# A change to a kernel

A Trainium2 kernel in raw Bass. Each change is traced through the code before it is run; then its result is given, and at the end why.

## The inputs

From the reference program:

~~~python
D_MODEL = 1024
BATCH = 1
SEQ = 512
DEPTH = 2
CHUNK = 64
N_META = 16
EPS = 1e-6
NEG = -1e30
D_FF = 2816
MIX_A = D_MODEL // 2
CONV_W = 3
B_HEADS = 8
B_KV_HEADS = 2
B_GROUP = B_HEADS // B_KV_HEADS
B_HEAD_DIM = 64
WINDOW = 128
WINDOW_CHUNKS = WINDOW // CHUNK
N_BUCKETS = 32
MAX_DIST = 128
POOL_WIDTH = D_MODEL // 2
POOL_GROUPS = 4
POOL_GROUP_DIM = POOL_WIDTH // POOL_GROUPS
POOL_WINDOWS = (2, 4, 8, 16)
M_HEADS = 4
M_HEAD_DIM = 128
M_WIDTH = M_HEADS * M_HEAD_DIM
N_EVEN = (DEPTH + 1) // 2
N_ODD = DEPTH // 2
EV_IN = 3 * MIX_A + B_HEADS * B_HEAD_DIM + 2 * B_KV_HEADS * B_HEAD_DIM
EV_CAT = MIX_A + B_HEADS * B_HEAD_DIM
OD_IN = POOL_WIDTH + 4 * M_WIDTH + 2 * M_HEADS
OD_CAT = POOL_WIDTH + M_WIDTH
kernel_name = 'hybrid_conv_swa_pool_mlstm_macaron'
_drawn_inputs = setup_inputs
def setup_inputs(seed: int = 0) -> dict:
    key = jax.random.key(seed)
    ks = jax.random.split(key, 17)
    f32 = jnp.float32
    def nrm(k, shape, s):
        return jax.random.normal(k, shape, f32) * s
    x = nrm(ks[0], (BATCH, SEQ, D_MODEL), 1.0)
    meta_tokens = nrm(ks[1], (N_META, D_MODEL), 1.0)
    rel_bias = nrm(ks[2], (N_BUCKETS, B_HEADS), 0.3)
    norm_gains = 1.0 + nrm(ks[3], (DEPTH, 3, D_MODEL), 0.02)
    final_norm = 1.0 + nrm(ks[4], (D_MODEL,), 0.02)
    ffn_w_gate = nrm(ks[5], (DEPTH, 2, D_MODEL, D_FF), D_MODEL ** -0.5)
    ffn_w_up = nrm(ks[6], (DEPTH, 2, D_MODEL, D_FF), D_MODEL ** -0.5)
    ffn_w_down = nrm(ks[7], (DEPTH, 2, D_FF, D_MODEL), D_FF ** -0.5)
    ev_w_in = nrm(ks[8], (N_EVEN, D_MODEL, EV_IN), D_MODEL ** -0.5)
    ev_conv_w = nrm(ks[9], (N_EVEN, CONV_W, MIX_A), CONV_W ** -0.5)
    ev_sinks = nrm(ks[10], (N_EVEN, B_HEADS), 0.5)
    ev_w_out = nrm(ks[11], (N_EVEN, EV_CAT, D_MODEL), EV_CAT ** -0.5)
    od_w_in = nrm(ks[12], (N_ODD, D_MODEL, OD_IN), D_MODEL ** -0.5)
    f_bias = jnp.broadcast_to(jnp.linspace(3.0, 6.0, M_HEADS, dtype=f32), (N_ODD, M_HEADS))
    od_b_gates = jnp.concatenate([jnp.zeros((N_ODD, M_HEADS), f32), f_bias], axis=-1) \
        + nrm(ks[13], (N_ODD, 2 * M_HEADS), 0.1)
    od_pool_w = nrm(ks[14], (N_ODD, POOL_GROUPS, POOL_GROUP_DIM, POOL_GROUP_DIM), POOL_GROUP_DIM ** -0.5)
    od_pool_scale = 0.5 + nrm(ks[15], (N_ODD, POOL_WIDTH), 0.05)
    od_w_out = nrm(ks[16], (N_ODD, OD_CAT, D_MODEL), OD_CAT ** -0.5)
    return {'x': x, 'meta_tokens': meta_tokens, 'rel_bias': rel_bias, 'norm_gains': norm_gains,
            'final_norm': final_norm, 'ffn_w_gate': ffn_w_gate, 'ffn_w_up': ffn_w_up, 'ffn_w_down': ffn_w_down,
            'ev_w_in': ev_w_in, 'ev_conv_w': ev_conv_w, 'ev_sinks': ev_sinks, 'ev_w_out': ev_w_out,
            'od_w_in': od_w_in, 'od_b_gates': od_b_gates, 'od_pool_w': od_pool_w,
            'od_pool_scale': od_pool_scale, 'od_w_out': od_w_out}
def setup_inputs(seed=0):
    import zlib
    import numpy as np
    out = dict(_drawn_inputs(seed))
    spreads = {}
    factors = {'final_norm': 2.871, 'ev_sinks': 8.0, 'od_pool_scale': 3.196}
    for name, (base, spread) in spreads.items():
        noise = np.random.default_rng([zlib.crc32(name.encode()), seed]).standard_normal(out[name].shape)
        drawn = base * np.exp(spread * noise) if base else spread * noise
        out[name] = __import__('jax').numpy.asarray(drawn.astype(out[name].dtype))
    for name, factor in factors.items():
        out[name] = (out[name] * factor).astype(out[name].dtype)
    return out
~~~

## The kernel

This version passes the check below. Parts that the changes do not touch are left out, as marked.

~~~python
import concourse.bass as bass
from concourse import mybir
from contextlib import ExitStack
F32 = mybir.dt.float32
F32R = mybir.dt.float32r
ALU = mybir.AluOpType
ACT = mybir.ActivationFunctionType
AX = mybir.AxisListType
P = 128
D_MODEL = 1024
D_FF = 2816
N_META = 16
# ... lines 13 to 16 left out
KT = D_MODEL // P
FT = D_FF // P
HALF = L // 2
BACK = 256
FRONT = L - BACK
# ... lines 22 to 125 left out
ENDS = ((N_META, N_META + BACK), (N_META + BACK, L))
# ... lines 127 to 135 left out
def trunk(nc, x_dram, gains, w_gu, w_dn, ev_in, ev_out, od_in, od_out, conv_w, sinks, rel_bias, gate_b, pool_w,
          pool_scale, ident_in, onehot_in, causal_in, sel_in, out):
    table_dram = nc.dram_tensor("bias_table", [P, 8, TABLE], F32, kind="Internal").ap()
    with ExitStack() as ctx:
# ... lines 140 to 152 left out
        rms = sb("rms", [P, L])
        gate = sb("gate", [P, L])
        ss = sb("ss", [P, L])
# ... lines 156 to 160 left out
        up = sb("up", [P, L])
# ... lines 162 to 168 left out
        ones = sb("ones", [P, P])
        ident = sb("ident", [P, P])
# ... lines 171 to 176 left out
        eps_sb = sb("eps_sb", [P, 1])
# ... lines 178 to 255 left out
        gates, f_abs, gates_low = sq, ss, up
        pool_u, pool_d = gate, (up[:, :], spare[:, 2, 0:L])
        o_sig, y_mem = ss, sq
        psum = ctx.enter_context(nc.psum_tensor("psum", [P, 8, 512], F32))
# ... lines 260 to 271 left out
        stat_done, root_ready, rms_ready = sem("stat_done"), sem("root_ready"), sem("rms_ready")
        silu_ready, hh_ready, hl_ready = sem("silu_ready"), sem("hh_ready"), sem("hl_ready")
        end_done, end_x, x_gained = sem("end_done"), sem("end_x"), sem("x_gained")
        out_ready, final_pool, rms_copied = sem("out_ready"), sem("final_pool"), sem("rms_copied")
# ... lines 276 to 279 left out
        probs_ready, pt_done, pt_ready = sem("probs_ready"), sem("pt_done"), sem("pt_ready")
        pv_done, at_h, at_l = sem("pv_done"), sem("at_h"), sem("at_l")
        z_ready, conv_ready, cv_h, cv_l = sem("z_ready"), sem("conv_ready"), sem("cv_h"), sem("cv_l")
        gates_ready, softplus_ready, rows_ready, rowexp_ready = sem("gates_ready"), sem("softplus_ready"), sem("rows_ready"), sem("rowexp_ready")
        cols_done, cols_ready = sem("cols_done"), sem("cols_ready")
        rows_zero, rows_high, rows_low, sel_ready = sem("rows_zero"), sem("rows_high"), sem("rows_low"), sem("sel_ready")
        tok_done, tok_ready, kw_ready = sem("tok_done"), sem("tok_ready"), sem("kw_ready")
        spread_done, darg_ready, decay_ready, qw_ready = sem("spread_done"), sem("darg_ready"), sem("decay_ready"), sem("qw_ready")
        h_turned, v_ones, vmeta_ready, kv_done = sem("h_turned"), sem("v_ones"), sem("vmeta_ready"), sem("kv_done")
        sd_ready, state_ready, num_done, outcome, h_ready = sem("sd_ready"), sem("state_ready"), sem("num_done"), sem("outcome"), sem("h_ready")
        pool_ready, pool_done, po_h, po_l = sem("pool_ready"), sem("pool_done"), sem("po_h"), sem("po_l")
        sig_ready, yd_ready, yd_h, yd_l = sem("sig_ready"), sem("yd_ready"), sem("yd_h"), sem("yd_l")
        a11_high, s3_high, s2_high = sem("a11_high"), sem("s3_high"), sem("s2_high")
        s1_high, s4_high, a22_high = sem("s1_high"), sem("s4_high"), sem("a22_high")
        s3_sum, s1_sum, s2_sum, s4_sum = sem("s3_sum"), sem("s1_sum"), sem("s2_sum"), sem("s4_sum")
        a11_low, s3_low, s2_low = sem("a11_low"), sem("s3_low"), sem("s2_low")
        s1_low, s4_low, a22_low = sem("s1_low"), sem("s4_low"), sem("a22_low")
        p1_done, p2_done, p3_done, p4_done = sem("p1_done"), sem("p2_done"), sem("p3_done"), sem("p4_done")
        p5_done, p6_done, p7_done = sem("p5_done"), sem("p6_done"), sem("p7_done")
        p1_copied, u_copied, p7_out, u_out = sem("p1_copied"), sem("u_copied"), sem("p7_out"), sem("u_out")
        c22_out, a_out, c21_out, b_scaled, b_up = sem("c22_out"), sem("a_out"), sem("c21_out"), sem("b_scaled"), sem("b_up")
        silu_a, silu_b, high_a, high_b = sem("silu_a"), sem("silu_b"), sem("high_a"), sem("high_b")
        xg_ready, t1_ready, t2_ready, t_ready = sem("xg_ready"), sem("t1_ready"), sem("t2_ready"), sem("t_ready")
        first_high, others_high, t1_negative = sem("first_high"), sem("others_high"), sem("t1_negative")
        form_ready, first_ready, u_added = sem("form_ready"), sem("first_ready"), sem("u_added")
        down_front, down_back, down_scaled = sem("down_front"), sem("down_back"), sem("down_scaled")
        table_kept = sem("table_kept")
        a12_split, b21_split = sem("a12_split"), sem("b21_split")
# ... lines 308 to 313 stand in the diff
            return (ap2d[:, N_META:L] if real else ap2d[:, 0:L]).rearrange("p (h t) -> p h t", h=2)
        def width(real):
            return BACK if real else HALF
        def std_product(f):
            return up2 if f == STD_F - 1 else up[:, :]
        def acc(slot, real=False):
            return psum[:, 2 * slot, 0:SEQ] if real else psum[:, 2 * slot:2 * slot + 2, 0:HALF]
        def parts(slot, real=False):
            if real:
                return [(psum[:, 2 * slot, 0:SEQ], slice(N_META, L))]
            return [(psum[:, 2 * slot + j, 0:HALF], slice(HALF * j, HALF * (j + 1))) for j in range(2)]
        def front(slot):
            return psum[:, 2 * slot, 0:FRONT]
        def back(slot, part):
            return psum[:, 2 * slot + 1, BACK * part:BACK * (part + 1)]
        def f32(ap):
            return ap.bitcast(F32)
        def ss_part(part):
            return ss_parts[:, part, :]
        def gain(v, m):
            return g_sb[:, bass.ds(KT * v + m, 1)]
        def a12_in(g):
            return first_12 if leads(g) else high_12
        def raw_quarter(kind, g):
            return raw[:, raw_slot(kind, g), :]
        def real_from(name):
            return name == "od_out" or name[:4] == "ffn3"
        def store(queue, first, count, a, b):
# ... lines 342 to 344 left out
        def _(sp):
# ... lines 346 to 398 left out
            for dst, src in ((ident[:, :], ident_in), (sink_sb[:, :], sinks), (conv_sb[:, :], conv_w),
# ... lines 400 to 443 left out
            a, b = ENDS[0]
            sp.wait_ge(out_ready, 4)
# ... lines 446 to 448 left out
            sp.wait_ge(out_ready, 6)
            store(sp, 6, 2, a, b)
            a, b = ENDS[1]
            for first, count, ready in ((0, 2, 2), (2, 2, 4), (6, 2, 6)):
                sp.wait_ge(out_ready, 6 + ready)
# ... lines 454 to 456 left out
        def _(act):
# ... lines 458 to 473 left out
            def warm(function):
# ... lines 475 to 477 left out
                act.activation(root_warm[:, at:at + 1], ones[:, 0:1], function)
# ... lines 479 to 533 left out
            def split_x(v, m, to):
                act.activation(to[:, m, 0, :], x[:, m, :], ACT.Copy, scale=gain(v, m)).then_inc(xh_ready, 1)
            def gained(v, m, real):
                at = B11 if m < 4 else B21
                act.activation(ff[:, at:at + 2, m % 4, 0:width(real)], halves(x[:, m, :], real), ACT.Copy,
                               scale=gain(v, m)).then_inc(xg_ready, 1)
            def first_forms(q, j, real):
# ... lines 541 to 543 left out
                act.activation(ff[:, T2, j, 0:w], ff[:, T1, j, 0:w], ACT.Copy, scale=-1.0).then_inc(t1_negative, 1)
# ... lines 545 to 555 left out
            def high_sum(v):
                act.wait_ge(ss_ready, KT * (v + 1))
                act.activation(ss_part(0), ss[:, :], ACT.Copy).then_inc(ss_high, 1)
            def root(v, real=False):
                act.wait_ge(stat_done, v + 1)
                act.activation(two(rms[:, :], real), acc(3, real), ACT.Sqrt, scale=1.0 / D_MODEL,
                               bias=eps_sb[:, 0:1]).then_inc(root_ready, 1)
            def pair_root(v, real):
                act.wait_ge(stat_done, v + 1)
                for h in range(2):
                    last = act.activation(halves(rms, real)[:, h, :], psum[:, 4 * h + 3, 0:width(real)], ACT.Sqrt,
                                          scale=1.0 / D_MODEL, bias=eps_sb[:, 0:1])
                last.then_inc(root_ready, 1)
# ... lines 569 to 579 left out
            def p7_copy(n, real):
                to = halves((up2 if n % 2 else gate2), real)[:, 1, :]
                act.wait_ge(p7_done, n + 1)
                act.activation(to, psum[:, 4 * (n % 2) + 3, 0:width(real)], ACT.Copy, scale=-1.0).then_inc(p7_out, 1)
            def u_negative(n, real):
                to = halves((up2 if n % 2 else gate2), real)[:, 0, :]
                act.wait_ge(p6_done, n + 1)
                act.activation(to, psum[:, 4 * (n % 2) + 2, 0:width(real)], ACT.Copy, scale=-1.0).then_inc(u_out, 1)
            def hidden_high(g, real, b):
# ... lines 589 to 593 left out
                else:
                    act.wait_ge(a_out, 2 * g + 2)
                    act.activation(hs[:, k, 0, lo:L], up[:, lo:L], ACT.Copy).then_inc(high_a, 1)
            def groups(q, p):
# ... lines 598 to 601 left out
                for g in range(first, end):
# ... lines 603 to 647 left out
                    act.activation(gate[:, lo:L], gate[:, lo:L], ACT.Silu).then_inc(silu_a, 1)
# ... lines 649 to 669 left out
            def down(q, p):
# ... lines 671 to 676 left out
                if last:
                    warm(ACT.Sqrt)
                for i in range(KT):
# ... lines 680 to 683 left out
                    if x_next and i == 7:
                        warm(ACT.Sqrt)
                    if not real:
                        act.wait_ge(chunk_done, n + 2 * i + 2)
                        act.wait_ge(acc_free, t + i)
                        act.activation(spare[:, 2, 0:BACK], back(i % 4, 1), ACT.Copy).then_inc(down_back, 1)
# ... lines 690 to 697 left out
                    elif last and i < KT - 1:
# ... lines 699 to 701 left out
                        act.activation(xm, xm, ACT.Copy, scale=gain(6, i)).then_inc(x_gained, 1)
# ... lines 703 to 722 left out
            def out_tiles(name, q):
                n, t, g, real = CHUNK[name], TILE[name], GROUP[q, 0][0], real_from(name)
                for i in range(KT):
                    if i == 7:
                        warm(ACT.Sqrt)
# ... lines 728 to 760 left out
            warm(ACT.Sqrt)
            act.wait_ge(ss_zero, 1)
            for m in range(KT):
                if m >= 2:
                    act.wait_ge(ss_ready, m - 1)
                act.activation((sq, up)[m % 2][:, :], x[:, m, :], ACT.Square).then_inc(sq_ready, 1)
            high_sum(0)
            act.activation(sq[0:8, 0:TABLE], table[:, :], ACT.Copy).then_inc(table_kept, 1)
            def std_silu(f):
                act.wait_ge(acc_free, 2 * f + 1)
                act.activation(gate[:, :], gate[:, :], ACT.Silu).then_inc(silu_ready, 1)
# ... lines 772 to 831 left out
            def exponents(i):
# ... lines 833 to 836 left out
                for e in range(nh):
                    row_p = probs[0:nq, i % 3, e * nk:(e + 1) * nk]
                    act.activation(row_p, row_p, ACT.Exp, bias=top[0:nq, i % 3, e:e + 1],
# ... lines 840 to 879 left out
            for s in range(OD_TILES):
                next_high(CHUNK["od_in"] + s)
                if s == 1:
# ... lines 883 to 887 left out
                    act.activation(f, f, ACT.Exp, scale=-1.0).then_inc(act_step, 1)
                    act.wait_ge(act_step, 2)
                    act.activation(f, f, ACT.Ln, bias=1.0).then_inc(softplus_ready, 1)
                if s == 5:
                    act.wait_ge(rows_ready, 1)
                    for c in range(MC):
                        t0 = N_META + P * c
                        last = act.activation(r_w[:, t0:t0 + P], r_m[:, t0:t0 + P], ACT.Exp, scale=-1.0,
                                              bias=m_prev[:, c + 1:c + 2])
                        if c < MC - 1:
                            act.activation(r_ws[:, t0:t0 + P], r_a[:, t0:t0 + P], ACT.Exp, bias=neg_end[:, c + 1:c + 2])
                    act.activation(r_ws[:, 0:N_META], r_a[:, 0:N_META], ACT.Exp, bias=neg_end[:, 0:1])
                    last.then_inc(act_step, 1)
                    act.activation(r_b[:, N_META:L], r_b[:, N_META:L], ACT.Exp, scale=-1.0).then_inc(rowexp_ready, 1)
                    act.wait_ge(rows_zero, 1)
                    act.activation(row_parts[0:MH, 0, :], r_m[:, N_META:L], ACT.Copy, scale=-1.0)
# ... lines 904 to 914 left out
                    act.activation(v_tok[:, 0:4, 0:P], psum[:, 7, :].rearrange("p (c d) -> p c d", c=4), ACT.Copy).then_inc(tok_ready, 1)
                if s in D_SLOT:
                    h = D_SLOT.index(s)
                    act.wait_ge(h_turned, h + 1)
                    act.activation(h_mem[:, h, :], psum[:, 4, :], ACT.Copy).then_inc(outcome, 1)
                if s in A2_SLOT:
                    h = A2_SLOT.index(s)
                    act.wait_ge(spread_done, h + 1)
                    act.activation(v_tok[0:N_META, 4, 0:P], psum[0:N_META, 7, 0:P], ACT.Copy).then_inc(vmeta_ready, 1)
                    act.wait_ge(darg_ready, h + 1)
                    act.activation(decay[:, :, :], decay[:, :, :], ACT.Exp).then_inc(decay_ready, 1)
                if s in POOL_SLOT:
                    g = POOL_SLOT.index(s)
                    act.wait_ge(pool_done, g + 1)
                    act.activation(hs[:, g, 0, N_META:L], psum[:, POOL_BANK[g], :], ACT.Copy,
                                   scale=pools_sb[:, g:g + 1]).then_inc(po_h, 1)
                if s >= 17:
                    h = s - 17
                    act.wait_ge(acc_free, TILE["od_in"] + s + 1)
                    act.activation(o_sig[:, N_META:L], o_sig[:, N_META:L], ACT.Sigmoid).then_inc(sig_ready, 1)
                    act.wait_ge(yd_ready, h + 1)
                    act.activation(hs[:, 4 + h, 0, N_META:L], y_mem[:, N_META:L], ACT.Copy).then_inc(yd_h, 1)
            out_tiles("od_out", 3)
            groups(3, 0)
            down(3, 0)
            groups(3, 1)
            down(3, 1)
            for h, (a, b) in enumerate(ENDS):
# ... lines 943 to 952 stand in the diff
        def _(pool):
            steps = [0]
            def link(ins):
                steps[0] += 1
                ins.then_inc(pool_step, 1)
                pool.wait_ge(pool_step, steps[0])
            def clear_ss(v):
                if v:
                    pool.wait_ge(stat_done, v)
                pool.memset(ss[:, :], 0.0).then_inc(ss_zero, 1)
                pool.wait_ge(ss_zero, v + 1)
            clear_ss(0)
            clear_ss(1)
            pool.memset(zbuf[:, 0:2], 0.0).then_inc(pool_step, 1)
            steps[0] += 1
            pool.wait_ge(pool_step, steps[0])
            for s in range(EV_TILES):
                if s == 4:
                    pool.wait_ge(acc_free, TILE["ev_in"] + 5)
                    for b in range(1, 4):
                        t0 = N_META + HD * (2 * b - 1)
                        pool.tensor_copy(k_band[:, b - 1, 0:N_META], kT[:, 0:N_META])
                        last = pool.tensor_copy(k_band[:, b - 1, N_META:KEYS], kT[:, t0:t0 + 3 * HD])
                    last.then_inc(band_ready, 1)
                if s == 5:
                    pool.wait_ge(acc_free, TILE["ev_in"] + 6)
                    for b in range(1, 4):
                        t0 = N_META + HD * (2 * b - 1)
# ... lines 981 to 990 left out
            for s in range(OD_TILES):
                if s == 0:
                    pool.wait_ge(chunk_done, CHUNK["od_in"])
                    pool.memset(v_tok[:, :, P:P + 1], 1.0).then_inc(v_ones, 1)
                    pool.memset(f32(row_parts[:, :, :]), 0.0).then_inc(rows_zero, 1)
                if s in A2_SLOT:
                    h = A2_SLOT.index(s)
                    pool.wait_ge(cols_ready, 3)
                    pool.wait_ge(tok_ready, 3 * h + 2)
                    for c in range(3):
                        pool.tensor_scalar(k_w[:, c, :], k_tok[:, c, :], cols[:, 4 + c, h:h + 1], None, ALU.mult)
                    pool.tensor_scalar(k_w[0:N_META, 3, :], k_tok[0:N_META, 3, :], cols[0:N_META, 7, h:h + 1],
                                       None, ALU.mult).then_inc(kw_ready, 1)
                if OD_ORDER[s][0] == "p":
                    g = OD_ORDER[s][1]
                    w = POOL_WINDOWS[g]
                    pool.wait_ge(acc_free, TILE["od_in"] + s + 1)
                    src, lo = pool_u[:, :], 1
                    for r in range(g + 1):
                        dst = spare[:, r % 2, 0:L]
                        link(pool.tensor_tensor(dst[:, lo:L], src[:, lo:L], src[:, lo - (1 << r):L - (1 << r)], ALU.add))
                        src, lo = dst, lo + (2 << r)
                    if g >= 2:
                        pool.wait_ge(pool_done, g - 1)
                    d = pool_d[g % 2]
                    link(pool.tensor_scalar(d[:, N_META:L], src[:, N_META:L], 1.0 / w, None, ALU.mult))
                    pool.tensor_tensor(d[:, N_META:L], d[:, N_META:L], pool_u[:, N_META:L],
                                       ALU.subtract).then_inc(pool_ready, 1)
            pool.wait_ge(yd_l, 4)
            clear_ss(5)
# ... lines 1021 to 1027 stand in the diff
        def _(dve):
            steps = [0]
            def link(ins):
                steps[0] += 1
                ins.then_inc(dve_step, 1)
                dve.wait_ge(dve_step, steps[0])
            def low(n):
                slot = n % RING
                dve.wait_ge(wh_ready, n + 1)
                w = chunk_cols(n)
                dve.tensor_tensor(wl[:, slot, 0:w], raw[:, slot, 0:w], f32(wh[:, slot, 0:w]), ALU.subtract).then_inc(wl_ready, 1)
            def low_gates(n):
                slot = n % RING
                dve.wait_ge(wh_ready, n + 1)
                beside = wh[:, slot, :].rearrange("p (k c) -> p k c", k=KT)
                source = raw[:, slot, :].rearrange("p (k c) -> p k c", k=KT)
                dve.tensor_tensor(beside[:, :, 64:100], source[:, :, 0:36], f32(beside[:, :, 0:36]),
                                  ALU.subtract).then_inc(wl_ready, 1)
            def next_low(n):
                if n + RING == CHUNK["od_in"]:
                    low_gates(n + RING)
                elif n + RING < CHUNKS:
                    low(n + RING)
            def low_a11(g):
                dve.wait_ge(a11_high, g + 1)
                dve.tensor_tensor(wl[:, 4, :], raw_quarter("a11", g), f32(wh[:, 4, :]), ALU.subtract).then_inc(a11_low, 1)
            def sum_s3(g):
                dve.wait_ge(raw_in[raw_slot("a11", g)], RAW_COUNT["a11", g])
# ... lines 1056 to 1119 left out
            def add_square(v, i, real=False):
                lo = N_META if real else 0
                dve.wait_ge(sq_ready, i + (KT * v + 1))
                dve.tensor_tensor(ss[:, lo:L], ss[:, lo:L], sq[:, lo:L], ALU.add).then_inc(ss_ready, 1)
                dve.wait_ge(ss_ready, i + (KT * v + 1))
            def low_sum(v):
                dve.wait_ge(ss_high, SPLIT[v] + 1)
                dve.tensor_tensor(ss_part(1), ss[:, :], f32(ss_part(0)), ALU.subtract).then_inc(ss_low, 1)
# ... lines 1128 to 1166 left out
            def norm(v, real=False):
                dve.wait_ge(root_ready, v + 1)
                lo = N_META if real else 0
                dve.reciprocal(rms[:, lo:L], rms[:, lo:L]).then_inc(rms_ready, 1)
                dve.wait_ge(rms_ready, v + 1)
            def scaled(dst, slot, real=False):
                return dve.tensor_tensor(dst, acc(slot, real), two(rms[:, :], real), ALU.mult)
# ... lines 1174 to 1178 left out
            def down_residual(m, slot):
                downs[0] += 1
                dve.scalar_tensor_tensor(out=gate[:, 0:FRONT], in0=front(slot), scalar=0.5, in1=rms[:, 0:FRONT],
                                         op0=ALU.mult, op1=ALU.mult)
                dve.wait_ge(down_back, downs[0])
                dve.tensor_tensor(gate[:, FRONT:L], back(slot, 0), spare[:, 2, 0:BACK], ALU.add).then_inc(down_front, 1)
                dve.wait_ge(down_front, downs[0])
                dve.scalar_tensor_tensor(out=gate[:, FRONT:L], in0=gate[:, FRONT:L], scalar=0.5, in1=rms[:, FRONT:L],
                                         op0=ALU.mult, op1=ALU.mult).then_inc(down_scaled, 1)
                dve.wait_ge(down_scaled, downs[0])
                return dve.tensor_tensor(x[:, m, :], x[:, m, :], gate[:, :], ALU.add)
            def real_residual(m, slot):
                downs[0] += 1
                dve.scalar_tensor_tensor(out=gate[:, N_META:L], in0=acc(slot, True), scalar=0.5, in1=rms[:, N_META:L],
                                         op0=ALU.mult, op1=ALU.mult).then_inc(down_scaled, 1)
                dve.wait_ge(down_scaled, downs[0])
                return dve.tensor_tensor(x[:, m, N_META:L], x[:, m, N_META:L], gate[:, N_META:L], ALU.add)
            def rows_a(base, real):
                return psum[:, base:base + 2, 0:width(real)]
            def c22(n, real):
# ... lines 1199 to 1201 left out
                if leads(g):
                    u = halves((up2 if n % 2 else gate2), real)[:, 0, :]
                    bank = psum[:, 4 * (n % 2) + 1, 0:width(real)]
# ... lines 1205 to 1207 left out
                    dve.tensor_tensor(bank, bank, u, ALU.subtract).then_inc(u_added, 1)
# ... lines 1209 to 1217 left out
            def gate_a_out(g, real):
                dve.wait_ge(p3_done, 2 * g + 1)
                dve.tensor_tensor(halves(gate, real), rows_a(0, real), halves(rms, real), ALU.mult).then_inc(a_out, 1)
            def up_a_out(g, real):
                dve.wait_ge(p3_done, 2 * g + 2)
                dve.wait_ge(silu_a, g + 1)
                dve.tensor_tensor(halves(up, real), rows_a(4, real), halves(gate, real), ALU.mult).then_inc(a_out, 1)
            def gate_b_scale(g, real):
                lo = N_META if real else 0
                dve.wait_ge(c21_out, 2 * g + 1)
                dve.tensor_tensor(gate2[:, lo:L], gate2[:, lo:L], rms[:, lo:L], ALU.mult).then_inc(b_scaled, 1)
# ... lines 1229 to 1233 left out
            def hidden_low(g, real, b):
# ... lines 1235 to 1239 left out
                else:
                    dve.wait_ge(high_a, g + 1)
                    source = up
# ... lines 1243 to 1391 left out
            def std_gate(f):
                dve.wait_ge(chunk_done, 2 * f + 1)
                scaled(two(gate[:, :]), 2 * f % 4).then_inc(acc_free, 1)
            def std_up(f):
                dve.wait_ge(chunk_done, 2 * f + 2)
                dve.wait_ge(silu_ready, f + 1)
                dve.tensor_tensor(two(std_product(f)), acc((2 * f + 1) % 4), two(gate[:, :]), ALU.mult).then_inc(acc_free, 1)
# ... lines 1399 to 1401 left out
            dve.memset(eps_sb[:, :], EPS)
            dve.memset(ones[:, :], 1.0).then_inc(ones_set, 1)
            dve.wait_ge(ones_set, 1)
            dve.tensor_copy(ones_r[:, :], ones[:, :]).then_inc(ones_set, 1)
# ... lines 1406 to 1417 left out
            for m in range(KT):
                dve.wait_ge(sq_ready, m + 1)
                dve.tensor_tensor(ss[:, :], ss[:, :], (sq, up)[m % 2][:, :], ALU.add).then_inc(ss_ready, 1)
# ... lines 1421 to 1478 left out
            def softmax_scores(i):
# ... lines 1480 to 1482 left out
                if b is not None:
                    scores = psum[:, 4:6, :].rearrange("p b (h k) -> p (b h) k", h=2)[:, :, 0:nk]
                    bias = (bias_0 if b == 0 else bias_n)[:, 4 * hh_i:4 * hh_i + 4, :]
# ... lines 1486 to 1498 left out
                else:
                    dve.scalar_tensor_tensor(out=pr, in0=scores, scalar=HD ** -0.5, in1=bias, op0=ALU.mult,
                                             op1=ALU.add).then_inc(s_used, 1)
                dve.wait_ge(s_used, i + 1)
                link(dve.tensor_reduce(tp, pr, AX.X, ALU.max))
                link(dve.tensor_tensor(tp, tp, sk, ALU.max))
                link(dve.tensor_scalar(tp, tp, -1.0, None, ALU.mult))
                dve.tensor_tensor(sink_e[0:nq, i % 3, 0:nh], sk, tp, ALU.add).then_inc(top_ready, 1)
            def softmax_probs(i):
# ... lines 1508 to 1512 left out
                link(dve.tensor_tensor(tt, tt, sink_e[0:nq, i % 3, 0:nh], ALU.add))
                link(dve.reciprocal(tt, tt))
# ... lines 1515 to 1528 left out
            def conv_taps(j):
                dve.wait_ge(z_ready, j + 1)
                y = conv_x[:, :]
                link(dve.tensor_scalar(y, zbuf[:, 0:L], conv_sb[:, 3 * j:3 * j + 1], None, ALU.mult))
                for tap in (1, 2):
                    link(dve.scalar_tensor_tensor(out=y, in0=zbuf[:, tap:tap + L], scalar=conv_sb[:, 3 * j + tap:3 * j + tap + 1],
# ... lines 1535 to 1544 left out
            for s in range(EV_TILES):
# ... lines 1546 to 1560 left out
                if s == 4:
                    dve.wait_ge(bias_in, 48)
                    for e in range(8):
                        dve.tensor_scalar(bias_n[:, e, 0:N_META], ones[:, 0:N_META], rb_far[:, e:e + 1], None, ALU.mult)
                    dve.memset(bias_n[0:HD, :, KEYS - HD:KEYS], NEG)
                    dve.memset(bias_n[HD:P, :, N_META:N_META + HD], NEG)
                    link(dve.memset(bias_0[0:HD, :, N_META + HD:N_META + P], NEG))
# ... lines 1568 to 1579 left out
            def gate_biases():
                link(dve.scalar_tensor_tensor(out=gates[0:36, :], in0=gates[0:36, :], scalar=gateb_sb[0:36, 0:1],
                                              in1=gates_low[0:36, :], op0=ALU.add, op1=ALU.add))
                dve.tensor_scalar(m_prev[:, 0:1], ones[0:MH, 0:1], 0.0, None, ALU.mult).then_inc(gates_ready, 1)
            gate_spans = [(0, N_META)] + [(N_META + P * c, P) for c in range(MC)]
            def forget_sums():
                dve.wait_ge(softplus_ready, 1)
                link(dve.scalar_tensor_tensor(out=r_m[:, :], in0=gates[32:36, :], scalar=0.0, in1=f_abs[32:36, :],
                                              op0=ALU.min, op1=ALU.subtract))
                for t0, w in gate_spans:
                    last = dve.tensor_tensor_scan(r_b[:, t0:t0 + w], ones[0:MH, 0:w], r_m[:, t0:t0 + w], 0.0, ALU.mult, ALU.add)
                link(last)
                link(dve.tensor_tensor(r_a, gates[0:MH, :], r_b[:, :], ALU.subtract))
            def running_max(first, end_span):
                for c in range(first, end_span):
                    t0, w = gate_spans[c]
                    link(dve.tensor_tensor_scan(r_m[:, t0:t0 + w], r_a[:, t0:t0 + w], r_a[:, t0:t0 + w],
# ... lines 1597 to 1599 left out
                    link(dve.tensor_tensor(m_prev[:, c + 1:c + 2], r_b[:, end:end + 1], r_m[:, end:end + 1], ALU.add))
# ... lines 1601 to 1613 left out
            def scores_and_states(h):
# ... lines 1615 to 1620 left out
                kv = [psum[:, bank, at:at + P + 1] for bank in (6, 7) for at in (0, 256)]
                link(dve.tensor_copy(state[:, 0, :], kv[0]))
                for c in range(1, MC):
                    ins = dve.scalar_tensor_tensor(out=state[:, c, :], in0=state[:, c - 1, :], scalar=dec[:, c - 1:c],
                                                   in1=kv[c], op0=ALU.mult, op1=ALU.add)
                    if c < MC - 1:
                        link(ins)
                ins.then_inc(state_ready, 1)
            def memory_out(h):
                dve.wait_ge(outcome, 2 * h + 1)
                link(dve.tensor_tensor(den[:, :], den[:, :], cols[:, 8:8 + MC, h], ALU.max))
                link(dve.reciprocal(den[:, :], den[:, :]))
# ... lines 1633 to 1638 left out
            for s in range(OD_TILES):
# ... lines 1640 to 1643 left out
                if s == 0:
                    dve.tensor_tensor(two(gates_low[0:36, :]), psum[64:100, 2 * slot:2 * slot + 2, 0:HALF],
                                      two(rms[64:100, :]), ALU.mult)
                    dve.tensor_tensor(two(gates[0:36, :]), psum[0:36, 2 * slot:2 * slot + 2, 0:HALF], two(rms[0:36, :]),
                                      ALU.mult).then_inc(acc_free, 1)
                    dve.wait_ge(acc_free, t + 1)
                elif kind in "kvq":
                    if g >= 2:
                        dve.wait_ge(kv_done, g - 1)
                    if kind == "q":
                        dve.tensor_tensor(mqT[:, g % 2, :], acc(slot, True), rms[:, N_META:L], ALU.mult).then_inc(acc_free, 1)
# ... lines 1655 to 1691 left out
                if s in B_SLOT:
                    scores_and_states(B_SLOT.index(s))
                if s in POOL_SLOT:
                    g = POOL_SLOT.index(s)
                    dve.wait_ge(po_h, g + 1)
                    dve.scalar_tensor_tensor(out=hs[:, g, 1, N_META:L], in0=psum[:, POOL_BANK[g], :], scalar=pools_sb[:, g:g + 1],
                                             in1=f32(hs[:, g, 0, N_META:L]), op0=ALU.mult, op1=ALU.subtract).then_inc(po_l, 1)
                if s >= 17:
                    h = s - 17
                    dve.wait_ge(sig_ready, h + 1)
                    dve.wait_ge(outcome, 2 * h + 2)
                    dve.tensor_tensor(y_mem[:, N_META:L], o_sig[:, N_META:L], h_mem[:, h, :], ALU.mult).then_inc(yd_ready, 1)
                    dve.wait_ge(yd_h, h + 1)
                    dve.tensor_tensor(hs[:, 4 + h, 1, N_META:L], y_mem[:, N_META:L], f32(hs[:, 4 + h, 0, N_META:L]),
                                      ALU.subtract).then_inc(yd_l, 1)
            out_tiles("od_out", 3)
            groups(3, 0)
            down(3, 0)
            groups(3, 1)
            down(3, 1)
            def last_residual(h):
                a, b = ENDS[h]
                dve.wait_ge(end_done, h + 1)
                downs[0] += 1
                dve.scalar_tensor_tensor(out=gate[:, a:b], in0=psum[:, 6 + h, 0:BACK], scalar=0.5, in1=rms[:, a:b],
                                         op0=ALU.mult, op1=ALU.mult).then_inc(down_scaled, 1)
                dve.wait_ge(down_scaled, downs[0])
                dve.tensor_tensor(x[:, KT - 1, a:b], x[:, KT - 1, a:b], gate[:, a:b], ALU.add).then_inc(end_x, 1)
# ... lines 1720 to 1730 stand in the diff
                a, b = ENDS[h]
                dve.wait_ge(rms_copied, h + 1)
                dve.wait_ge(end_x, h + 1)
                dve.tensor_tensor(x[:, 6, a:b], x[:, 6, a:b], psum[:, 2 + h, 0:BACK], ALU.mult).then_inc(out_ready, 1)
                dve.scalar_tensor_tensor(out=x[:, 7, a:b], in0=x[:, 7, a:b], scalar=gain(6, 7), in1=psum[:, 2 + h, 0:BACK],
                                         op0=ALU.mult, op1=ALU.mult).then_inc(out_ready, 1)
            last_residual(0)
            dve.wait_ge(up_squares, 1)
            dve.tensor_tensor(ss[:, ENDS[0][0]:ENDS[0][1]], ss[:, ENDS[0][0]:ENDS[0][1]], up[:, ENDS[0][0]:ENDS[0][1]],
                              ALU.add).then_inc(ss_ready, 1)
            last_norm(0)
            last_residual(1)
            last_tiles(0)
            last_norm(1)
            last_tiles(1)
        @block.tensor
        def _(pe):
            def passes(outs, slot, col, both, k, start, stop, beside=False, at=None):
                w = slice(col * P, (col + 1) * P)
                at = k if at is None else at
                steps = ((wh, 0), (wh, 1)) if beside else ((wh, 0), (wh, 1), (wl, 0))
                for p, (weights, part) in enumerate(steps):
                    for dst, tok in outs:
                        last = pe.matmul(dst, weights[:, slot, w], both[:, at, part, tok],
                                         start=start and p == 0, stop=stop and p == len(steps) - 1)
                return last
            def ffn_passes(acc_at, slot, col, both, k, start, stop):
                w = slice(col * P, (col + 1) * P)
# ... lines 1759 to 1784 left out
            def sums(v, slot, real=False):
# ... lines 1786 to 1790 left out
                last.then_inc(stat_done, 1)
# ... lines 1792 to 1794 left out
            def pair_sums(v, real):
# ... lines 1796 to 1799 left out
                lo, w = (N_META, BACK) if real else (0, HALF)
                for h in range(2):
                    last = pe.matmul(psum[:, 4 * h + 3, 0:w], ones[:, :], ss[:, lo + w * h:lo + w * (h + 1)], start=True, stop=True)
                last.then_inc(stat_done, 1)
            def product(weights, slot, s, x_form, bank, start, real, q=None):
                w = width(real)
                for j in range(4):
# ... lines 1807 to 1810 left out
                    pe.matmul(psum[:, bank, 0:w], wh[:, slot, cols], high_x, start=start and j == 0, stop=False,
                              skip_group_check=True)
                    pe.matmul(psum[:, bank, 0:w], wh[:, slot, cols], low_x, start=False, stop=False, skip_group_check=True)
                    last = pe.matmul(psum[:, bank, 0:w], wl[:, slot, cols], high_x, start=False, stop=j == 3,
# ... lines 1815 to 1830 left out
            def p7(n, real, q=None):
# ... lines 1832 to 1835 left out
                if leads(g) and PASS_OF[g][1] == 0 and PASS_OF[g][0]:
                    pe.wait_ge(root_ready, V_FFN[PASS_OF[g][0]] + 1)
# ... lines 1838 to 1987 left out
            for _ in range(10):
                pe.matmul(psum[:, 7, 0:P], ones[:, :], ones[:, :], start=True, stop=True)
            for c in range(2 * STD_F):
                free(c)
                if c == 3:
                    pe.wait_ge(root_ready, 1)
# ... lines 1994 to 1999 left out
            def v_transposes():
                pe.wait_ge(acc_free, TILE["ev_in"] + 6)
                pe.wait_ge(far_ready, 1)
                for b in range(4):
                    t0 = N_META + P * b
                    pe.transpose(psum[:, 6, P * b:P * (b + 1)], vT[:, t0:t0 + P], ident[:, :])
                for b in range(3):
                    pe.transpose(psum[0:80, 7, P * b:P * (b + 1)], far_src[:, b, :], ident[:, :])
                pe.transpose(psum[0:N_META, 7, 3 * P:4 * P], vT[:, 0:N_META], ident[:, :]).then_inc(vt_done, 1)
# ... lines 2009 to 2031 left out
            def transpose_probs(i):
# ... lines 2033 to 2038 left out
                if b is None:
                    for e in range(8):
                        last = pe.transpose(psum[0:N_META, 7, N_META * e:N_META * (e + 1)],
                                            probs[0:N_META, i % 3, N_META * e:N_META * (e + 1)], ident[0:N_META, 0:N_META])
# ... lines 2043 to 2046 left out
                for e in range(4):
                    pr = probs[:, i % 3, e * nk:(e + 1) * nk]
                    pe.transpose(psum[0:far, 7, P * e:P * (e + 1)], pr[:, 0:far], ident[:, :])
                    last = pe.transpose(psum[:, 6, P * e:P * (e + 1)], pr[:, far:nk], ident[:, :])
# ... lines 2051 to 2076 left out
            for s in range(EV_TILES):
                t = TILE["ev_in"] + s
                free(t)
                if s == 3:
                    pe.wait_ge(root_ready, 2)
# ... lines 2082 to 2102 left out
            def turn_columns():
                pe.wait_ge(rowexp_ready, 1)
                pe.wait_ge(acc_free, TILE["od_in"] + 4)
                for c in range(MC):
                    t0 = N_META + P * c
                    pe.transpose(psum[:, 5, MH * c:MH * (c + 1)], r_a[:, t0:t0 + P], ident[0:MH, 0:MH])
                    if c < 3:
                        pe.transpose(psum[:, 5, MH * (4 + c):MH * (5 + c)], r_ws[:, t0:t0 + P], ident[0:MH, 0:MH])
                    pe.transpose(psum[:, 5, MH * (8 + c):MH * (9 + c)], r_b[:, t0:t0 + P], ident[0:MH, 0:MH])
                pe.transpose(psum[0:N_META, 5, MH * 7:MH * 8], r_ws[:, 0:N_META], ident[0:MH, 0:MH]).then_inc(cols_done, 1)
            def token_major(h):
# ... lines 2114 to 2122 left out
                for c in range(3):
                    t0 = N_META + P * c
                    pe.transpose(psum[:, 4, P * c:P * (c + 1)], mkT[:, j, t0:t0 + P], ident[:, :])
                pe.transpose(psum[0:N_META, 4, 3 * P:4 * P], mkT[:, j, 0:N_META], ident[:, :])
                for c in range(4):
                    t0 = N_META + P * c
                    last = pe.transpose(psum[:, 7, P * c:P * (c + 1)], mvT[:, j, t0:t0 + P], ident[:, :])
                last.then_inc(tok_done, 1)
            def spread(h):
# ... lines 2132 to 2137 left out
                for j, bank in enumerate((5, 6)):
                    pe.matmul(psum[:, bank, :], sel[:, h, :], row_parts[:, j, :], start=True, stop=True)
                pe.transpose(psum[0:N_META, 7, 0:P], mvT[:, h % 2, 0:N_META], ident[:, :]).then_inc(spread_done, 1)
            def scores_and_updates(h):
# ... lines 2142 to 2151 left out
                for c, (kc, vc, rows) in enumerate(((3, 4, N_META), (0, 0, P), (1, 1, P), (2, 2, P))):
                    bank, at = 6 + c // 2, 256 * (c % 2)
                    last = pe.matmul(psum[:, bank, at:at + P + 1], k_w[0:rows, kc, :], v_tok[0:rows, vc, :],
# ... lines 2155 to 2163 left out
            def turn_back(h):
# ... lines 2165 to 2169 left out
                for c in range(MC):
                    last = pe.transpose(psum[:, 4, P * c:P * (c + 1)], h_tok[:, c, :], ident[:, :])
# ... lines 2172 to 2180 left out
            for s in range(OD_TILES):
                t = TILE["od_in"] + s
                free(t)
                if s == 3:
                    pe.wait_ge(root_ready, 5)
# ... lines 2186 to 2193 left out
                    pooled(POOL_SLOT.index(s))
                if s in C_SLOT:
                    memory(C_SLOT.index(s))
                if s in A_SLOT:
                    token_major(A_SLOT.index(s))
                if s in D_SLOT:
                    turn_back(D_SLOT.index(s))
                if s in A2_SLOT:
                    spread(A2_SLOT.index(s))
                if s in B_SLOT:
                    scores_and_updates(B_SLOT.index(s))
            def odd_ready(k):
                if k < 4:
                    pe.wait_ge(po_l, k + 1)
                else:
                    pe.wait_ge(yd_l, k - 3)
            for m in range(KT):
                mixed("od_out", m, odd_ready, real=True)
            ffn(3, 0)
            ffn(3, 1)
            free(TILES - 1)
            wide = PASS_F[1] // 2
            for h, (a, b) in enumerate(ENDS):
                for part in range(2):
                    n = CHUNKS - 2 + part
                    pe.wait_ge(wl_ready, n + 1)
                    for k in range(wide * part, wide * (part + 1)):
                        if h == 1 and k == 5:
# ... lines 2222 to 2234 stand in the diff
    import numpy as np
    import concourse.bacc as bacc
    from concourse.bass_utils import run_bass_kernel_spmd
    f = np.float32
    def tiles(w):
        k, m = w.shape
        return np.ascontiguousarray(w.reshape(k // P, P, m // P, P).transpose(2, 1, 0, 3).reshape(m // P, P, k))
    def columns(v):
        return v.reshape(-1, P).T
    x_t = np.concatenate([np.asarray(meta_tokens), np.asarray(x)[0]], axis=0).T.reshape(KT, P, L).transpose(1, 0, 2)
    gains = np.concatenate([columns(np.asarray(norm_gains).reshape(-1)), columns(np.asarray(final_norm))], axis=1)
    gate_up = np.stack([np.asarray(ffn_w_gate), np.asarray(ffn_w_up)], axis=2)
    gate_up = gate_up.reshape(4, 2, KT, P, FT, P).transpose(0, 4, 1, 3, 2, 5).reshape(4 * CHUNKS_UP, P, CW)
    down = np.asarray(ffn_w_down).reshape(4, FT, P, KT, P).transpose(0, 3, 2, 1, 4).reshape(4 * KT, P, D_FF)
    pair = [h for t in range(4) for h in (t, t + 4)]
    head_cols = np.concatenate([np.arange(HD) + HD * h for h in pair])
    order = [tile + 4 * half for tile, half in (head_place(0, e) for e in range(8))]
    tile_cols = np.arange(P)
    ev_cols = [1536 + head_cols, 2048 + tile_cols, 2176 + tile_cols]
    for j in range(4):
        ev_cols += [1024 + P * j + tile_cols, P * j + tile_cols, 512 + P * j + tile_cols]
    ev_i = tiles(np.asarray(ev_w_in)[0][:, np.concatenate(ev_cols)])
    ev_o = tiles(np.asarray(ev_w_out)[0][np.concatenate([512 + head_cols, np.arange(512)])])
    w = np.asarray(od_w_in)[0]
    gate_w = np.zeros((D_MODEL, P), f)
    gate_w[:, 0:MH], gate_w[:, 32:32 + MH] = w[:, 2560:2564], w[:, 2564:2568]
    at = {"p": 0, "q": 512, "k": 1024, "v": 1536, "o": 2048}
    od_cols = [at[kind] + P * j + tile_cols for kind, j in OD_ORDER[1:]]
# ... lines 2263 to 2275 left out
    data = {
# ... lines 2277 to 2282 left out
        "ident": np.eye(P, dtype=f), "onehot": onehot, "causal": causal, "sel": sel,
# ... lines 2284 to 2294 left out
    return np.ascontiguousarray(y.reshape(D_MODEL, SEQ).T)[None]
~~~

## The check

Each version is built for the chip and then run in the instruction-level simulator with its race detector on. The run must end, and the outputs must be finite and agree with the reference within bounds. A version can fail by a data race, a semaphore race, a deadlock, NaN or inf, wrong values, a read of memory that it has not written, or a refusal by the build. The simulator fills memory that was never written with NaN and refuses most reads of bytes that still belong to an earlier tile.

## Change 1, to the kernel above

~~~diff
--- before.py
+++ after.py
@@ -308,6 +308,10 @@
         block = ctx.enter_context(nc.Block())
         def token_chunks():
             return psum[:, 5:7, :].rearrange("p b (i t) -> p (b i) t", i=2)[:, :, 0:P + 1]
+        def end_roots():
+            return gate[:, BACK:BACK + 2]
+        def end_diagonals():
+            return gate[:, 0:BACK]
         def two(ap2d, real=False):
             return ap2d[:, N_META:L] if real else ap2d.rearrange("p (a b) -> p a b", a=2)
         def halves(ap2d, real):
@@ -943,10 +947,16 @@
                 act.wait_ge(end_x, h + 1)
                 act.activation(up[:, a:b], x[:, KT - 1, a:b], ACT.Square).then_inc(up_squares, 1)
                 act.wait_ge(stat_done, 7 + h)
-                act.activation(rms[:, a:b], psum[:, h, 0:BACK], ACT.Sqrt, scale=1.0 / D_MODEL,
-                               bias=eps_sb[:, 0:1]).then_inc(root_ready, 1)
-                act.wait_ge(rms_ready, 7 + h)
-                act.activation(psum[:, 2 + h, 0:BACK], rms[:, a:b], ACT.Copy).then_inc(rms_copied, 1)
+                if h:
+                    act.activation(end_roots(), psum[:, 4:6, 0], ACT.Sqrt, scale=1.0 / D_MODEL,
+                                   bias=eps_sb[:, 0:1]).then_inc(root_ready, 1)
+                    act.wait_ge(rms_copied, 2)
+                    act.activation(rms[:, a:b], psum[:, 3, 0:BACK], ACT.Copy).then_inc(rms_ready, 1)
+                else:
+                    act.activation(rms[:, a:b], psum[:, 0, 0:BACK], ACT.Sqrt, scale=1.0 / D_MODEL,
+                                   bias=eps_sb[:, 0:1]).then_inc(root_ready, 1)
+                    act.wait_ge(rms_ready, 7)
+                    act.activation(psum[:, 2, 0:BACK], rms[:, a:b], ACT.Copy).then_inc(rms_copied, 1)
             act.wait_ge(final_pool, 4)
             store(act, 4, 2, a, b)
         @block.gpsimd
@@ -1021,7 +1031,7 @@
             clear_ss(6)
             pool.wait_ge(x_gained, KT - 1)
             for h, (a, b) in enumerate(ENDS):
-                pool.wait_ge(rms_ready, 7 + h)
+                pool.wait_ge(rms_ready, 7 + 2 * h)
                 for m in (4, 5):
                     pool.tensor_tensor(x[:, m, a:b], x[:, m, a:b], rms[:, a:b], ALU.mult).then_inc(final_pool, 1)
         @block.vector
@@ -1720,11 +1730,20 @@
             def last_norm(h):
                 a, b = ENDS[h]
                 dve.wait_ge(root_ready, 7 + h)
-                dve.reciprocal(rms[:, a:b], rms[:, a:b]).then_inc(rms_ready, 1)
-                dve.wait_ge(rms_ready, 7 + h)
-                dve.wait_ge(x_gained, KT - 1)
-                dve.tensor_tensor(x[:, 0, a:b], x[:, 0, a:b], rms[:, a:b], ALU.mult).then_inc(out_ready, 1)
-                dve.wait_ge(rms_copied, h + 1)
+                if h:
+                    link(dve.reciprocal(end_roots(), end_roots()))
+                    for c in range(2):
+                        last = dve.tensor_scalar(end_diagonals()[:, P * c:P * (c + 1)], ident[:, :], end_roots()[:, c:c + 1], None, ALU.mult)
+                    last.then_inc(rms_ready, 1)
+                    dve.wait_ge(x_gained, KT - 1)
+                    dve.wait_ge(rms_copied, 2)
+                    dve.tensor_tensor(x[:, 0, a:b], x[:, 0, a:b], psum[:, 3, 0:BACK], ALU.mult).then_inc(out_ready, 1)
+                else:
+                    dve.reciprocal(rms[:, a:b], rms[:, a:b]).then_inc(rms_ready, 1)
+                    dve.wait_ge(rms_ready, 7)
+                    dve.wait_ge(x_gained, KT - 1)
+                    dve.tensor_tensor(x[:, 0, a:b], x[:, 0, a:b], rms[:, a:b], ALU.mult).then_inc(out_ready, 1)
+                    dve.wait_ge(rms_copied, 1)
                 for m in (1, 2, 3):
                     dve.tensor_tensor(x[:, m, a:b], x[:, m, a:b], psum[:, 2 + h, 0:BACK], ALU.mult).then_inc(out_ready, 1)
             def last_tiles(h):
@@ -2222,13 +2241,18 @@
                             pe.wait_ge(ss_ready, KT * 7)
                             pe.matmul(psum[:, 0, 0:BACK], ones[:, :], ss[:, ENDS[0][0]:ENDS[0][1]],
                                       start=True, stop=True).then_inc(stat_done, 1)
-                            pe.matmul(psum[:, 1, 0:BACK], ones[:, :], ss[:, a:b], start=True, stop=False)
+                            for c in range(2):
+                                pe.matmul(psum[:, 4 + c, 0:1], ss[:, a + P * c:a + P * (c + 1)], ones[:, 0:1], start=True, stop=False)
                         last = passes([(psum[:, 6 + h, 0:BACK], slice(a, b))], n % RING, k - wide * part, hs, k,
                                       k == 0, k == 2 * wide - 1)
                 last.then_inc(end_done, 1)
             pe.wait_ge(up_squares, 2)
-            pe.matmul(psum[:, 1, 0:BACK], ones[:, :], up[:, ENDS[1][0]:ENDS[1][1]],
-                      start=False, stop=True).then_inc(stat_done, 1)
+            for c in range(2):
+                last = pe.matmul(psum[:, 4 + c, 0:1], up[:, ENDS[1][0] + P * c:ENDS[1][0] + P * (c + 1)], ones[:, 0:1],
+                                 start=False, stop=True)
+            last.then_inc(stat_done, 1)
+            pe.wait_ge(rms_ready, 8)
+            pe.matmul(psum[:, 3, 0:BACK], ones[:, :], end_diagonals(), start=True, stop=True).then_inc(rms_copied, 1)
 def kernel(x, meta_tokens, rel_bias, norm_gains, final_norm, ffn_w_gate, ffn_w_up, ffn_w_down, ev_w_in, ev_conv_w,
            ev_sinks, ev_w_out, od_w_in, od_b_gates, od_pool_w, od_pool_scale, od_w_out):
     import math
~~~

### Trace

1. Hunks in order.
- H1: `end_roots()` = `gate[:, 256:258]`, `end_diagonals()` = `gate[:, 0:256]` (BACK = 256).
- H2, ScalarE: h=0 unchanged. For h=1, Sqrt of `psum[:, 4:6, 0]` into `end_roots()`, wait `rms_copied` ≥ 2, copy bank 3 into `rms[:, a:b]`, increment `rms_ready`.
- H3, GpSimd: `rms_ready` wait becomes 7, then 9.
- H4, VectorE `last_norm(1)`: reciprocal of `end_roots()`, two `tensor_scalar` into `end_diagonals()`, `rms_ready` +1, wait `rms_copied` ≥ 2, tile 0 multiplied from bank 3.
- H5, TensorE: sums go to banks 4, 5 column 0; a new matmul into bank 3 waits `rms_ready` ≥ 8 and increments `rms_copied`. Bank 1 drops out.

2. Numbers. L = 16 + 512 = 528; ENDS = (16, 272), (272, 528). The new `gate` ranges are 0:256 and 256:258. `last_residual(0)` writes and reads `gate[:, 16:272]`, which overlaps both; `last_residual(1)` uses `gate[:, 272:528]`, which overlaps neither.

3. Values. `matmul(psum[:, 4+c, 0:1], ss[:, 272+128c : 400+128c], ones[:, 0:1])`: lhsT is [128, 128], rhs [128, 1], so partition t gets the sum over features of token 272+128c+t. The `up` matmul with `start=False` adds tile 7's squares. The two groups are in different banks, and the matmuls between them with `start=True` go to bank 7 (`6 + h`), so the written bits of banks 4 and 5 survive. The diagonals hold ident[p, j]·r[p, c]; `ones`ᵀ times them gives r[j, c] at column 128c+j on every partition. Bank 3 thus holds 1/rms of tokens 272..527 in order, what the old copy put in `psum[:, 2 + h]`. The arithmetic matches.

4. Legality. `psum[:, 4:6, 0]` is a [128, 2] read with a step of one bank, 512 elements along the partition, into a [128, 2] SBUF slice. The matmul operands are fp32 SBUF tensors, outputs within one bank. The `tensor_scalar` inputs all start at partition 0, with an fp32 pointer scalar. The new `tensor_tensor` takes one PSUM input. GpSimd reads `rms` in SBUF only. No rule is broken by the printed lines.

5. Counts. `rms_ready`: 6 before the end, 7 from `last_norm(0)`, 8 from the last diagonal, 9 from the ScalarE copy. Can the ScalarE increment be the eighth? It follows `rms_copied` ≥ 2, which comes from the matmul that waits for 8, so no. `rms_copied`: 1 from the h=0 copy; ScalarE issues that before the h=1 Square that gives `up_squares` 2, which TensorE awaits before the bank 3 matmul, and VectorE waited `rms_copied` ≥ 1 before making the eighth `rms_ready`. So 1 precedes 2. `stat_done` 7, 8 and `root_ready` 7, 8 keep their producers. Chain for h=1: `end_done` 2, `end_x` 2, `up_squares` 2, `stat_done` 8, `root_ready` 8, `rms_ready` 8, `rms_copied` 2, `rms_ready` 9. Every wait has its increment earlier in the chain; no cycle.

6. `gate` reuse. Is the Sqrt into `gate[:, 256:258]` ordered after `last_residual(0)` read it? That read carries `.then_inc(end_x, 1)`, and ScalarE did `act.wait_ge(end_x, h + 1)` at h=0. Closed. The diagonal writes to `gate[:, 0:256]` follow `dve.wait_ge(end_x, h + 1)` in `last_tiles(0)`, which precedes `last_norm(1)`. The `link` on the reciprocal orders the pointer-scalar read. Both ranges are written before being read. The matmul reads both diagonals on the increment of the second; VectorE is an in-order queue and the increment fires on that instruction's completion.

7. `rms[:, 272:528]` overwritten by ScalarE. The last reader of the old value is `in1=rms[:, a:b]` in `last_residual(1)`, completed at `down_scaled` before `end_x` 2, which ScalarE waits for. GpSimd reads the new value after `rms_ready` ≥ 9. Sound.

8. Banks 4 and 5, first write at h=1, k=5. They are `acc(2)`, used by down tile 6 (6 % 4 = 2; real, so bank 4). The matmul waits `ss_ready` ≥ 56. The body of VectorE's `down` is left out; printed are `free(TILES - 1)` before the loop and the final `ss` add after `last_residual(0)`, later in the VectorE stream than `down(3, 1)`. Nothing printed shows a reader left open. The Sqrt read waits `stat_done` ≥ 8, carried by the bank 5 matmul; matmuls complete in program order, so bank 4 is done, and nothing touches these banks afterwards.

9. Bank 3, write. The matmul is ordered after `rms_ready` 8, late in the VectorE stream; `last_tiles(0)` reads bank 2, not 3. No earlier user is still open in the printed lines.

10. Bank 3, reads. Before the change ScalarE wrote bank 3, and VectorE read it after `rms_copied` ≥ 2, with ScalarE finished. Now one increment releases two readers:
- ScalarE: `act.wait_ge(rms_copied, 2)`, then `act.activation(rms[:, a:b], psum[:, 3, 0:BACK], ACT.Copy)`.
- VectorE: `dve.wait_ge(rms_copied, 2)`, then the tile 0 multiply from `psum[:, 3, 0:BACK]`, tiles 1, 2, 3 from `psum[:, 2 + h, 0:BACK]`, then tiles 6 and 7 in `last_tiles(1)`.

Does any line put one engine after the other? VectorE's waits from here are `x_gained` ≥ 7, `rms_copied` ≥ 2 and `end_x` ≥ 2, all independent of the copy. The copy's `rms_ready` 9 is awaited by GpSimd alone. ScalarE waits on no `out_ready` before the copy. Both read all 128 partitions of the bank, so all four quadrants. The Trainium skill, page "PSUM — Partial Sum Buffer", states that two engines on one bank and quadrant at once raise a collision error, a ScalarE read with a VectorE read included, and that colliding readers mostly get wrong data. Released by the same increment, the two accesses are unordered and start together.

11. Removed waits. ScalarE's `rms_ready` ≥ 8 and VectorE's `rms_ready` ≥ 8 guarded the in-place reciprocal of `rms`, which no longer exists at h=1. What went with them is the role of `rms_copied` 2 as "ScalarE has left bank 3"; it now means only that TensorE has, which is the gap of step 10.

12. Weighing. Values, counts, `gate`, `rms` and banks 4, 5 close. The one open fault is the unordered ScalarE and VectorE reads of bank 3, present on every schedule since no semaphore links them. Both are reads, so a byte-level hazard does not exist and the failure depends on the bank conflict being flagged for two readers; how the simulator treats that pair the Trainium skill does not say. The forecast is a PSUM bank conflict, a data race, at the last norm.

Verdict before the run: it fails with a data race (chance of passing: 30 in 100).

### Result

The version failed with a data race.

~~~text
PsumBankConflict: PSUM bank conflict (core 0): Activation READ(psum) and the earlier DVE READ(psum) both use PSUM bank 3, partitions 0-31, and nothing orders them: the earlier instruction is DVE instruction #1826 and engine Activation is only synchronized with DVE instructions through #1822.
Prior Instruction I-8713 : DVE TensorTensor out=[dt.float32@x_set+1856:[[4224, 128], [1, 256]]] in=[dt.float32@x_set+1856:[[4224, 128], [1, 256]], dt.float32@psum_set+1536:[[4096, 128], [1, 256]]] op=AluOpType.mult  update:S[out_ready]++1
Current Instruction I-4212 : ACT Activation wait:S[rms_copied]>=2 out=[dt.float32@rms_set+272:[[528, 128], [1, 256]]] in=[dt.float32@psum_set+1536:[[4096, 128], [1, 256]], 0, 1, 0] func=ActivationFunctionType.Copy  update:S[rms_ready]++1
~~~

## Trying a fix

Step 10 found this fault. The prior DVE read, #1826, is tile 0's multiply; ACT's copy of bank 3 is ordered only after DVE #1822. Making VectorE also wait for `rms_ready` 9, the copy's own increment, puts all its bank 3 reads later.

~~~diff
--- before.py
+++ after.py
@@ -1738,4 +1738,5 @@
                     dve.wait_ge(x_gained, KT - 1)
                     dve.wait_ge(rms_copied, 2)
+                    dve.wait_ge(rms_ready, 9)
                     dve.tensor_tensor(x[:, 0, a:b], x[:, 0, a:b], psum[:, 3, 0:BACK], ALU.mult).then_inc(out_ready, 1)
                 else:
~~~

Tiles 0 to 3, 6 and 7 now read bank 3 only after ScalarE has left it. The copy needs `rms_copied` 2, whose matmul needs `rms_ready` 8, which VectorE has already issued, so no cycle appears and no count changes. GpSimd reads only `rms` in SBUF. A fault hidden behind this one, in left-out lines or in the values, is the remaining risk, and it looks small. Chance of passing: 93 in 100.

The patched version passed the check.

The run confirms that the bank conflict is gone and every wait is met; the patched version was not run on a chip. The patch cures the fault. ScalarE could instead wait for `out_ready` ≥ 12 before the copy, which VectorE reaches only after its six multiplies from bank 3; that version was not run. "is tile 0's multiply" is false: 1856 = 3·528 + 272, so it is tile 3's. "GpSimd reads only `rms`" omits `x`.

## Why change 1 failed

The rule that decides stands in the Trainium skill, page "PSUM — Partial Sum Buffer": two engines must not access one bank and quadrant at once, two readers included. Before the change ScalarE's own copy into `psum[:, 2 + h, 0:BACK]` raised `rms_copied`, so ScalarE had left the bank before VectorE read it. By the same page, overlapping reads on a chip raise a collision error and mostly return wrong data (not run).

The trace in hindsight. Step 10 decided it. The message settles the doubt of step 12: the simulator flags a ScalarE read against a VectorE read.

Step 3 is false in "the matmuls between them with `start=True` go to bank 7": bank 7's start falls at `k == 0`, before the sums open at `k == 5`, and the bank 7 matmuls in between have `start=False`. Its conclusion holds.

Steps 8 and 9 rested on left-out bodies (`down`, `free`), and the slot rule of the down tiles is printed only in ScalarE's `back(i % 4, 1)`, in the branch for `not real`. The patched version keeps the writes to banks 4, 5 and 3, so the simulator finds them ordered. The trace named no second fault, and the run showed none.

To carry over. When a change gives a PSUM bank another producer, list every engine that the producer's increment releases. Any two different engines that access the same bank and quadrant, two readers included, need an order between them, or separate banks or quadrants.
